# A change to a kernel

A Trainium2 kernel in raw Bass. Each change is traced through the code before it is run; then its result is given, and at the end why.

## The inputs

From the reference program:

~~~python
D_MODEL = 1024
BATCH = 1
SEQ = 128
DEPTH = 1
DEC_BATCH = 1
DEC_SEQ = 512
PAST_LEN = 128
GRID_W = 64
HEAD_DIM = 64
N_HEADS = D_MODEL // 128
N_KV_HEADS = N_HEADS // 4
KV_GROUP = N_HEADS // N_KV_HEADS
ATTN_CH = N_HEADS * HEAD_DIM
KV_CH = N_KV_HEADS * HEAD_DIM
CONV_CH = D_MODEL // 2
CONV_WIDTH = 31
POOL_WINDOWS = (2, 4, 8, 16)
POOL_GROUPS = 4
POOL_CH = D_MODEL // 2
POOL_GROUP_CH = POOL_CH // POOL_GROUPS
FOURIER_HEADS = 4
FOURIER_CH = D_MODEL // 2
FOURIER_HEAD_CH = FOURIER_CH // FOURIER_HEADS
MIX_WIDTH = ATTN_CH + CONV_CH + POOL_CH + FOURIER_CH
IN_COLS = ATTN_CH + 2 * KV_CH + 2 * CONV_CH + POOL_CH + FOURIER_CH
N_EXPERT_GROUPS = 4
EXPERTS_PER_GROUP = 4
N_EXPERTS = N_EXPERT_GROUPS * EXPERTS_PER_GROUP
TOP_K_IN_GROUP = 2
EXPERT_FF = D_MODEL // 4
ROPE_THETA = 10000.0
ROPE_PAIRS_PER_AXIS = HEAD_DIM // 4
Q_BLOCK = 128
EPS = 1e-6
N_MOD = 6
kernel_name = 'hybrid_flow_prefix_trunk_step'
~~~

The reference program's inputs, by name, type and shape:

~~~text
x_prompt: float32 [1, 128, 1024]
x_sample: float32 [1, 512, 1024]
cache_k: float32 [1, 1, 128, 2, 64]
cache_v: float32 [1, 1, 128, 2, 64]
c: float32 [1, 1024]
c_ctx: float32 [1024]
w_ada: float32 [1, 1024, 6144]
b_ada: float32 [1, 6144]
norm_mix: float32 [1, 1024]
norm_ffn: float32 [1, 1024]
w_in: float32 [1, 1024, 2816]
w_out: float32 [1, 2048, 1024]
q_norm: float32 [1, 64]
k_norm: float32 [1, 64]
conv_w: float32 [1, 31, 512]
conv_b: float32 [1, 512]
conv_ln_g: float32 [1, 512]
conv_ln_b: float32 [1, 512]
pool_w: float32 [1, 4, 128, 128]
pool_scale: float32 [1, 512]
router_group_w: float32 [1, 1024, 4]
router_group_b: float32 [1, 4]
router_expert_w: float32 [1, 1024, 16]
router_expert_b: float32 [1, 16]
moe_w_gate: float32 [1, 16, 1024, 256]
moe_w_up: float32 [1, 16, 1024, 256]
moe_w_down: float32 [1, 16, 256, 1024]
final_norm: float32 [1024]
~~~

## The kernel

This version passes the check below. Parts that the changes do not touch are left out, as marked.

~~~python
from contextlib import ExitStack
import numpy as np
import concourse.bass as bass
from concourse import mybir
P = 128
D = 1024
KB = D // P
N_LAT, N_CTX = 512, 128
TOK = N_LAT + N_CTX
TT = TOK // P
LT = N_LAT // P
HEADS, KV, HD = 8, 2, 64
GRP = HEADS // KV
QKV = (HEADS + 2 * KV) * HD
TAPS = 31
HALF = TAPS // 2
CU = HALF + N_LAT + HALF + N_CTX + HALF
CY = N_LAT + HALF + N_CTX
WINDOWS = (2, 4, 8, 16)
PPAD = 8
PU = PPAD + N_LAT + PPAD + N_CTX + PPAD
NE, EPG, NG, FF = 16, 4, 4, 256
CHUNK = 2048
NRAW = 4
EPS = 1e-6
N_ADA = 3 * KB
W_IN = [(0, KB, 768, 256, "u", 0), (0, KB, 1280, 256, "gate", 0), (0, 4, 0, 512, "q", 0), (4, 4, 0, 512, "q", 0), (0, KB, 512, 256, "kv", 0),
        (0, KB, 1024, 256, "u", 2), (0, KB, 1536, 256, "gate", 2), (0, KB, 1792, 256, "pool", 0), (0, KB, 2048, 256, "pool", 2),
        (0, 4, 2304, 512, "fu", 0), (4, 4, 2304, 512, "fu", 0)]
N_WIN = len(W_IN)
WIDE = ("u", "gate", "pool")
HN = N_LAT // 2 + 1
ROW_C, ROW_NMIX, ROW_NFFN, ROW_FIN, ROW_BADA, ROW_CB, ROW_LG, ROW_LB, ROW_PS = 0, 16, 24, 32, 40, 88, 92, 96, 100
N_ROWS = 104
C_ID, C_DCH, C_DPR, C_EDGE, N_CST = 0, 128, 384, 640, 768
R_U, R_TID, R_TRASH, R_E, R_IOTA, R_SUM, N_RT = 0, 128, 133, 136, 152, 168, 188
N_OV = 10
NTILE = NE + N_OV
Q1 = NE // 2
SETS = 3
def build(nc, x_prompt, x_sample, cache_k, cache_v, c, c_ctx, w_ada, b_ada, norm_mix, norm_ffn, w_in, w_out,
# ... lines 42 to 46 left out
    ALU, ACT, AX = mybir.AluOpType, mybir.ActivationFunctionType, mybir.AxisListType
    MUL, ADD, SUB = ALU.mult, ALU.add, ALU.subtract
    STREAM = [("ada", n) for n in range(6)] + [("w_in", 0), ("ada", 6), ("ada", 7), ("w_in", 1)]
# ... lines 50 to 54 left out
    WO_SLOT = [raw_of % NRAW for raw_of in (STREAM.index(("w_in", N_WIN - 2)), STREAM.index(("dft", 0)), STREAM.index(("w_in", N_WIN - 1)), STREAM.index(("ada", N_ADA - 1)))]
    ATT_SLOT, CX_SLOT = WO_SLOT[2], WO_SLOT[3]
    RAW = 16512
    HL = RAW + 32768
    XT = HL + 32768
    R1 = XT + 20480
    R2 = R1 + 40960
    L = R2 + 40960
    SM = L + 40960
    place = [SM]
    def at(name, shape, off, dt=f32):
        return nc.alloc_sbuf_tensor_at(name, [P] + shape, dt, offset=off)
    def small(name, shape, dt=f32):
        n = 4
        for s in shape:
            n *= s
        place[0] += (-place[0]) % 32
        t = at(name, shape, place[0], dt)
        place[0] += n
        return t
# ... lines 75 to 134 left out
    def rsmall(name, shape, dt=f32):
        n = 4
        for s in shape:
            n *= s
        t = at(name, shape, rp[0], dt)
        rp[0] += n + (-n) % 32
        assert rp[0] <= R2 + 40960
        return t
# ... lines 143 to 156 left out
    M_SLOT = [R1 + 8192 * n for n in range(5)] + [R2 + 8192 * n for n in range(4)]
# ... lines 158 to 172 left out
    Y_SLOT = [M_SLOT[n] for n in (0, 1, 2, 6, 7)]
# ... lines 174 to 189 left out
    PS = ctx.enter_context(nc.psum_tensor("ps", [P, 4096], f32))
    def pair(n, w=TOK):
        return PS[:, 1024 * n:1024 * n + w]
    def halves(n):
        return PS[:, 1024 * n:1024 * n + 1024].rearrange("p (h x) -> p h x", h=2)[:, :, 0:TOK // 2]
    def bank(n, a=0, b=512):
        return PS[:, 512 * n + a:512 * n + b]
    def sem(name):
        return ctx.enter_context(nc.semaphore(name))
    def sems(names):
        return [sem(n) for n in names.split()]
    tile_moved = [sem(f"tile_moved{t}") for t in range(TT)]
    raw_in = [sem(f"raw_in{s}") for s in range(NRAW)]
    cst_in, rows_in, tabs_in, poolw_in, cache_in, out_sent, zlist_in, tiles_in, g1_in, rt_in, arow_in = sems(
        "cst_in rows_in tabs_in poolw_in cache_in out_sent zlist_in tiles_in g1_in rt_in arow_in")
    dve_chain, pool_chain = sems("dve_chain pool_chain")
    ones_set, rowsT, vec_made, cond_made, sq_made, var_made, rs_raw, xs_made, xT_ps, xn_made = sems(
        "ones_set rowsT vec_made cond_made sq_made var_made rs_raw xs_made xT_ps xn_made")
    ada_used, ada_clear, a1_made, a1T_ps, gain_made, hf_made, hhi_made, hlo_made = sems(
        "ada_used ada_clear a1_made a1T_ps gain_made hf_made hhi_made hlo_made")
    hi_made, lo_made, win_used, cleared, unit_ps, unit_out, glu_made, conv_made = sems(
        "hi_made lo_made win_used cleared unit_ps unit_out glu_made conv_made")
    qk_sq, qk_var, qk_rsraw, qk_made, pooled_made, arow_step, rows_sent = sems(
        "qk_sq qk_var qk_rsraw qk_made pooled_made arow_step rows_sent")
    sums_ps, mean_read, csq_made, fpq_ps, fpq_made, lnv_made, ln_raw, ln_app, silu_z, cmix_hi, cmix_lo = sems(
        "sums_ps mean_read csq_made fpq_ps fpq_made lnv_made ln_raw ln_app silu_z cmix_hi cmix_lo")
    pm_ps, pm_hi, pm_lo, fm_ps, fm_hi, fm_lo = sems("pm_ps pm_hi pm_lo fm_ps fm_hi fm_lo")
    khi_made, klo_made, v1_made, kT_ps, kT_made = sems("khi_made klo_made v1_made kT_ps kT_made")
    kB_set, qs_hi, qs_lo, qb_ps, qb_made, s_ps, mx_made, tail_made, m_made, st_ps, p_made, pv_step, cx_made = sems(
        "kB_set qs_hi qs_lo qb_ps qb_made s_ps mx_made tail_made m_made st_ps p_made pv_step cx_made")
    rd_made, cn_made, am_hi, am_lo = sems("rd_made cn_made am_hi am_lo")
    wo_hi, wo_lo, wo_used, mo_ps, x2_made = sems(
        "wo_hi wo_lo wo_used mo_ps x2_made")
    h2_gain, h2_made, x2T_ps, x2T_made, lg_ps, wrc_step = sems("h2_gain h2_made x2T_ps x2T_made lg_ps wrc_step")
    gsub_made, gexp_made, A_made, rank_ps, slots_made, hot_made, idx_ps, idx_made, np_made, iota_in = sems(
        "gsub_made gexp_made A_made rank_ps slots_made hot_made idx_ps idx_made np_made iota_in")
    m_in = [sem(f"m_in{n}") for n in range(3 * SETS)]
    hid_made = [sem(f"hid_made{s}") for s in range(SETS)]
    xg_in = [sem(f"xg_in{q}") for q in range(2)]
    y_sent = [sem(f"y_sent{q}") for q in range(2)]
    g_hi, u_hi, gu_split, dh_made, dl_made, xt_ps, xt_hi, xt_lo, gu_ps, sg_made, ht_ps, ht_hi, ht_lo, dn_ps, ys_made, idxc_made = sems(
        "g_hi u_hi gu_split dh_made dl_made xt_ps xt_hi xt_lo gu_ps sg_made ht_ps ht_hi ht_lo dn_ps ys_made idxc_made")
    ya_in = [sem(f"ya_in{t}") for t in range(TT)]
    ya_scaled, x3_made, yo_made = sems("ya_scaled x3_made yo_made")
    wa = w_ada[0].rearrange("(k p) n -> p k n", p=P)
    wi = w_in[0].rearrange("(k p) n -> p k n", p=P)
    wo = w_out[0].rearrange("(k p) n -> p k n", p=P)
    w_g = moe_w_gate[0].rearrange("e (p k) n -> p e k n", p=P)
    w_u = moe_w_up[0].rearrange("e (p k) n -> p e k n", p=P)
    w_d = moe_w_down[0].rearrange("e (f p) n -> p e f n", p=P)
    y_slots = y_rows.rearrange("(p s) n -> p s n", s=NTILE)
    vector_rows = ((ROW_C, c.rearrange("a (r p) -> (a r) p", p=P)),
                   (ROW_C + 8, c_ctx.rearrange("(r p) -> r p", p=P)),
                   (ROW_NMIX, norm_mix.rearrange("a (r p) -> (a r) p", p=P)),
                   (ROW_NFFN, norm_ffn.rearrange("a (r p) -> (a r) p", p=P)),
                   (ROW_FIN, final_norm.rearrange("(r p) -> r p", p=P)),
                   (ROW_BADA, b_ada.rearrange("a (r p) -> (a r) p", p=P)),
                   (ROW_CB, conv_b.rearrange("a (r p) -> (a r) p", p=P)),
                   (ROW_LG, conv_ln_g.rearrange("a (r p) -> (a r) p", p=P)),
                   (ROW_LB, conv_ln_b.rearrange("a (r p) -> (a r) p", p=P)),
                   (ROW_PS, pool_scale.rearrange("a (r p) -> (a r) p", p=P)))
    N_WO = 8
    WO_PART = (2, 3, 0, 1)
    FM_PAIR = (0, 2, 1, 0)
    PM_PAIR = (2, 1, 0, 3)
    def raw_count(n):
        return n % NRAW, 16 * (n // NRAW + 1)
    def wo_count(i):
        s = WO_SLOT[i % NRAW]
        return s, 16 * (len(range(s, len(STREAM), NRAW)) + i // NRAW + 1)
    def wait_raw(eng, what, i):
        s, v = raw_count(STREAM.index((what, i))) if what != "w_out" else wo_count(i)
        eng.wait_ge(raw_in[s], v)
        return raw[s]
    UNITS_OF = [0 if k0 + nk < KB else 2 if what in WIDE else TT for k0, nk, _, _, what, _ in W_IN]
    FIRST_UNIT = [sum(UNITS_OF[:j]) for j in range(N_WIN)]
    N_UNITS = sum(UNITS_OF)
    UNIT_BANK = [0, 2, 4, 0] + [2, 3, 4, 5, 0] + [1, 2, 3, 4, 5] + [0, 2, 4, 0, 2, 4, 0, 2] + [4, 5, 0, 1, 2]
    UNIT_BANKS = [{b, b + 1} if n < 4 or 14 <= n < 22 else {b} for n, b in enumerate(UNIT_BANK)]
    UNIT_WAIT = [max([v + 1 for v in range(u) if UNIT_BANKS[u] & UNIT_BANKS[v]], default=0) for u in range(N_UNITS)]
    def unit_of(what, blk):
        j = [n for n in range(N_WIN) if W_IN[n][4] == what and UNITS_OF[n] and blk - W_IN[n][5] in range(UNITS_OF[n])][0]
        return FIRST_UNIT[j] + blk - W_IN[j][5]
    def wait_lo(eng, j):
        eng.wait_ge(lo_made, j + 1)
    def mixrow(k):
        return mix1[:, k] if k < 4 else mix2[:, k] if k < 8 else mix2[:, k - 8] if k < 12 else mix1[:, k - 8]
    def raw_set(i):
        return i % SETS if isinstance(i, int) else NE % SETS
    def hi_set(i):
        return i % 2 if isinstance(i, int) else 0
    def xt_set(i):
        return i % 2 if isinstance(i, int) else 0
    def set_count(i):
        return i // SETS + 1 if isinstance(i, int) else i - (NE - NE // SETS - 1)
    def load_weights(eng, e, q, m):
        at_e = slice(e, e + 1) if isinstance(e, int) else bass.ds(e, 1)
        src = (w_g, w_u, w_d)[m][:, at_e, :, :].rearrange("p a k n -> p (a k) n")
        eng.dma_start(m_raw[3 * q + m][:, :].rearrange("p (k n) -> p k n", k=KB if m < 2 else 2), src).then_inc(m_in[3 * q + m], 16)
    UNITS = HEADS + KV
    def n_keys(u):
        return 5 if u < HEADS else 1
    def key_count(u, kt):
        return 5 * min(u, HEADS) + max(u - HEADS, 0) + kt
    def slot_count(u, t):
        return LT * min(u, HEADS) + max(u - HEADS, 0) + t
    QB = [("q", 0), ("q", 1), ("q", 2), ("m", 0)]
    for u in range(UNITS):
        QB += [("m", u + 1)] * (u + 1 < UNITS) + [("q", u + 3)] * (u + 3 < UNITS)
    def unit_q(u):
        if u < HEADS:
            return [qs[u % 3][:, t, :, :] for t in range(LT)]
        g = u - HEADS
        return [qc[:, GRP * g + h, :, :] for h in (0, 2, 1, 3)]
    block = ctx.enter_context(nc.Block())
    @block.sync
    def _(sp):
        def chunk(n, src, k):
            s = n % NRAW
            sp.dma_start(raw[s][:, :].rearrange("p (k n) -> p k n", k=k), src).then_inc(raw_in[s], 16)
        def slot_free(n):
            if n < NRAW:
                return
            what, i = STREAM[n - NRAW]
            if what == "ada":
                sp.wait_ge(ada_used, i + 1)
            elif what == "w_in":
                wait_lo(sp, i)
            else:
                sp.wait_ge(fpq_ps, 4)
        def w_out_chunk(i):
            n, cc, s = i // 4, WO_PART[i % 4], WO_SLOT[i % 4]
            if i >= NRAW:
                sp.wait_ge(wo_lo, i - NRAW + 1)
            sp.dma_start(raw[s][:, :].rearrange("p (k n) -> p k n", k=4), wo[:, 4 * cc:4 * cc + 4, n * 512:(n + 1) * 512]).then_inc(raw_in[s], 16)
        for row, src in vector_rows[0:6]:
            sp.dma_start(rows1[row:row + src.shape[0], :], src).then_inc(rows_in, 16)
        sp.wait_ge(rows_in, 16 * 11)
        for t in range(TT):
            sp.dma_start(x[:, t, :], x_sample[0, t * P:(t + 1) * P, :] if t < LT else x_prompt[0]).then_inc(tile_moved[t], 16)
        for n, (what, i) in enumerate(STREAM):
            slot_free(n)
            if what == "ada":
                chunk(n, wa[:, i % KB:i % KB + 1, i // KB * CHUNK:(i // KB + 1) * CHUNK], 1)
            elif what == "w_in":
                k, nk, col, cols = W_IN[i][0:4]
                chunk(n, wi[:, k:k + nk, col:col + cols], nk)
            else:
                chunk(n, dft_d.rearrange("(t p) n -> p t n", p=P), LT)
        sp.wait_ge(qk_made, 1)
        sp.dma_start(new_k[0, 0].rearrange("s h d -> s (h d)"), qkv[:, LT, 512:640]).then_inc(out_sent, 16)
        sp.dma_start(new_v[0, 0].rearrange("s h d -> s (h d)"), qkv[:, LT, 640:768]).then_inc(out_sent, 16)
        wait_lo(sp, N_WIN - 2)
        for cnd in range(2):
            sp.dma_start(frow[cnd:64:32, :], norm_ffn[0].rearrange("(j n) -> j n", j=2)).then_inc(arow_in, 16)
        sp.wait_ge(cleared, 3)
        for g in range(2):
            for cnd in range(2):
                sp.dma_start(brow[cnd:P:32, g, :], b_ada[0, 2 * D + g * CHUNK:2 * D + (g + 1) * CHUNK].rearrange("(j n) -> j n", j=4)).then_inc(arow_in, 16)
        sp.wait_ge(win_used, 2)
        sp.dma_start(ck[:, :], cache_k[0, 0].rearrange("s h d -> s (h d)")).then_inc(cache_in, 16)
        sp.dma_start(cv[:, :], cache_v[0, 0].rearrange("s h d -> s (h d)")).then_inc(cache_in, 16)
        sp.wait_ge(arow_step, 1)
        for g in range(2):
            for cnd in range(2):
                sp.dma_start(mod_rows[cnd, g * CHUNK:(g + 1) * CHUNK].rearrange("(j n) -> j n", j=4), arow[cnd:P:32, g, :]).then_inc(rows_sent, 16)
        sp.wait_ge(unit_ps, N_UNITS)
        sp.dma_start(pool_wt[:, :, :], pool_w[0].rearrange("g c d -> c g d")).then_inc(poolw_in, 16)
        w_out_chunk(0)
        sp.wait_ge(fpq_ps, 4)
        w_out_chunk(1)
        sp.wait_ge(rows_sent, 64)
        sp.wait_ge(pv_step, key_count(UNITS, 0))
        w_out_chunk(2)
        row = mod_rows.rearrange("c (v n) -> c v n", v=4)
        for cnd in range(2):
            sp.dma_start(g1t[:, cnd, :], row[cnd, 0].partition_broadcast(P)).then_inc(g1_in, 16)
        sp.wait_ge(am_lo, 6)
        w_out_chunk(3)
        w_out_chunk(4)
        w_out_chunk(5)
        sp.wait_ge(cmix_lo, 4)
        for cnd in range(2):
            sp.dma_start(sh2t[:, cnd, :], row[cnd, 1].partition_broadcast(P)).then_inc(tiles_in, 16)
            sp.dma_start(gain2t[:, cnd, :], row[cnd, 2].partition_broadcast(P)).then_inc(tiles_in, 16)
        sp.dma_start(fint[:, :], final_norm.partition_broadcast(P)).then_inc(tiles_in, 16)
        sp.dma_start(wr[:, :, 0:4], router_group_w[0].rearrange("(k p) n -> p k n", p=P)).then_inc(rt_in, 16)
        sp.dma_start(wr[:, :, 4:20], router_expert_w[0].rearrange("(k p) n -> p k n", p=P)).then_inc(rt_in, 16)
        sp.dma_start(rt[:, :], rt_d[:, 0:N_RT]).then_inc(rt_in, 16)
        sp.dma_start(rbias[:, 0:4], router_group_b[0].partition_broadcast(P)).then_inc(rt_in, 16)
        sp.dma_start(rbias[:, 4:20], router_expert_b[0].partition_broadcast(P)).then_inc(rt_in, 16)
        w_out_chunk(6)
        w_out_chunk(7)
        sp.wait_ge(mo_ps, 2 * TT)
        sp.dma_start(iota[:, :], rt_d[:, N_RT:N_RT + P]).then_inc(iota_in, 16)
        def store_rows(t):
            sp.wait_ge(h2_made, t + 1)
            sp.dma_start(h2_rows[t * P:(t + 1) * P, :], h2k[t][:, :]).then_inc(tile_moved[t], 16)
        for i in range(SETS):
            for m in range(3):
                load_weights(sp, i, i, m)
            for t in ((0, 1), (2, 3, 4), ())[i]:
                store_rows(t)
        sp.wait_ge(np_made, 1)
        extra = sp.value_load(npi[0:1, 0:1], min_val=1, max_val=N_OV)
        first_e = sp.value_load(tile_e[0:1, NE:NE + 1], min_val=0, max_val=NE - 1)
        for i in range(NE + 2 - SETS):
            if i + SETS <= NE:
                sp.wait_ge(hid_made[raw_set(i)], set_count(i))
                load_weights(sp, i + SETS if i + SETS < NE else first_e, raw_set(i), 0)
                load_weights(sp, i + SETS if i + SETS < NE else first_e, raw_set(i), 1)
            if i >= 1:
                sp.wait_ge(dn_ps, i)
                load_weights(sp, i - 1 + SETS if i - 1 + SETS < NE else first_e, raw_set(i - 1), 2)
        for cnd in range(2):
            sp.dma_start(g2t[:, cnd, :], row[cnd, 3].partition_broadcast(P)).then_inc(g1_in, 16)
        with sp.Fori(0, extra) as r:
            e = sp.value_load(tile_e[0:1, bass.ds(r + (NE + 1), 1)], min_val=0, max_val=NE - 1)
            sp.wait_ge(hid_made[NE % SETS], r + (NE // SETS + 1))
            load_weights(sp, e, NE % SETS, 0)
            load_weights(sp, e, NE % SETS, 1)
            sp.wait_ge(dn_ps, r + (NE + 1))
            load_weights(sp, e, NE % SETS, 2)
        sp.wait_ge(y_sent[1], 16 * Q1)
        sp.wait_ge(y_sent[0], extra * 16 + 16 * Q1)
        for t in range(TT):
            sp.wait_ge(yo_made, t + 1)
            sp.dma_start(y_sample[0, t * P:(t + 1) * P, :] if t < LT else y_prompt[0], yb[t][:, :]).then_inc(tile_moved[t], 16)
        for t in range(TT):
            sp.wait_ge(tile_moved[t], 48)
        sp.wait_ge(rows_sent, 64)
        sp.wait_ge(zlist_in, 16)
        sp.wait_ge(out_sent, 32)
    @block.tensor
    def _(pe):
        pe.wait_ge(cst_in, 16)
        pe.wait_ge(rows_in, 16 * 11)
        idc = cst[:, C_ID:C_ID + P]
        pe.transpose(bank(5, 0, N_ROWS), rows1[0:N_ROWS, :], idc[0:N_ROWS, 0:N_ROWS])
        pe.transpose(bank(5, 128, 128 + 4 * TAPS), rows2[0:4 * TAPS, :], idc[0:4 * TAPS, 0:4 * TAPS]).then_inc(rowsT, 1)
        def transposes():
            for k in range(KB):
                if k == 0:
                    pe.wait_ge(xs_made, TT)
                if k >= 3:
                    pe.wait_ge(xn_made, k - 2)
                for t in range(TT):
                    tr = pe.transpose(pair(k % 3)[:, t * P:(t + 1) * P], xs[:, t, k * P:(k + 1) * P], idc)
                tr.then_inc(xT_ps, 1)
        def ada_chunk(n):
            k, w = n % KB, wait_raw(pe, "ada", n)
            if n == KB:
                pe.wait_ge(ada_clear, 2)
            if n == 2 * KB:
                pe.wait_ge(a1_made, 1)
            for j in range(4):
                mm = pe.matmul(bank(7 if n // KB == 1 else 6)[32 * j:32 * j + 2, :], condT[:, k, :], w[:, 512 * j:512 * (j + 1)], start=(k == 0), stop=(k == KB - 1))
            mm.then_inc(ada_used, 1)
        pe.wait_ge(cond_made, 1)
        pe.wait_ge(ada_clear, 1)
        for n in range(KB):
            ada_chunk(n)
            if n == 4:
                transposes()
        pe.wait_ge(a1_made, 1)
        pe.wait_ge(xn_made, KB)
        for b in range(4):
            tr = pe.transpose(bank(5, b * P, (b + 1) * P), a1q[:, b * P:(b + 1) * P], idc)
        tr.then_inc(a1T_ps, 1)
        def split_mm(out, wh, wl, mh, ml, first, last):
            pe.matmul(out, wh, mh, start=first, stop=False)
            pe.matmul(out, wh, ml, start=False, stop=False)
            return pe.matmul(out, wl, mh, start=False, stop=last)
        for j, (k0, nk, _, cols, what, _) in enumerate(W_IN):
            wait_lo(pe, j)
            hi = w_hi[j % 2][:, :].rearrange("p (k n) -> p k n", k=nk)
            lo = w_lo[j % 2][:, :].rearrange("p (k n) -> p k n", k=nk)
            ends = k0 + nk == KB
            for v in range(2 if what in WIDE else TT):
                u = FIRST_UNIT[j] + v
                if UNIT_WAIT[u] and k0 == 0:
                    pe.wait_ge(unit_out, UNIT_WAIT[u])
                for k in range(nk):
                    first, last = k0 + k == 0, k0 + k == KB - 1
                    if u == 0:
                        pe.wait_ge(hlo_made, k + 1)
                    if what in WIDE:
                        out = halves(UNIT_BANK[u] // 2)
                        wh, wl = hi[:, k, v * P:(v + 1) * P], lo[:, k, v * P:(v + 1) * P]
                        for c in range(2):
                            tok = slice(c * TOK // 2, (c + 1) * TOK // 2)
                            pe.matmul(out[:, c], wh, hT[:, k, 0, tok], start=first, stop=False)
                            pe.matmul(out[:, c], wh, hT[:, k, 1, tok], start=False, stop=False)
                        for c in range(2):
                            tok = slice(c * TOK // 2, (c + 1) * TOK // 2)
                            mm = pe.matmul(out[:, c], wl, hT[:, k, 0, tok], start=False, stop=last)
                    else:
                        tok = slice(v * P, (v + 1) * P)
                        out = bank(UNIT_BANK[u], 0, cols)
                        mm = split_mm(out, hT[:, k0 + k, 0, tok], hT[:, k0 + k, 1, tok], hi[:, k, :], lo[:, k, :], first, last)
                if ends:
                    mm.then_inc(unit_ps, 1)
            if not ends:
                mm.then_inc(win_used, 1)
            for n in range(KB + 2 * j, min(KB + 2 * j + 2, N_ADA)):
                ada_chunk(n)
        pe.wait_ge(unit_out, N_UNITS)
        def over_channels(out, row):
            for a, b in ((0, 512), (512, CY)):
                mm = pe.matmul(out[:, a:b], ones[:, :], row[:, a:b], start=True, stop=True)
            return mm
        table = wait_raw(pe, "dft", 0)[:, :].rearrange("p (t n) -> p t n", t=LT)
        def keys_T(kt):
            if kt == 0:
                pe.wait_ge(arow_step, 3)
            pe.wait_ge(klo_made, kt + 1)
            if kt >= 2:
                pe.wait_ge(kT_made, kt - 1)
            for n in range(4):
                hl, j = n // 2, n % 2
                tr = pe.transpose(bank(6 + kt % 2, n * P, (n + 1) * P), ks[kt % 2][:, hl, j, :, :].rearrange("p a d -> p (a d)").bitcast(f32), ident[:, :])
            tr.then_inc(kT_ps, 1)
        for h in range(4):
            if h == 3:
                pe.wait_ge(fpq_made, 1)
            out = pair((1 + h) % 3, D).rearrange("p (a n) -> p a n", a=2)
            for t in range(LT):
                chans = fu[:, t, h * P:(h + 1) * P]
                pe.matmul(out[:, 0, 0:HN], chans, table[:, t, 0:HN], start=(t == 0), stop=(t == LT - 1))
                pe.matmul(out[:, 1, 0:HN - 2], chans, table[:, t, HN:N_LAT], start=(t == 0), stop=(t == LT - 1))
            for part in range(2):
                mm = pe.matmul(out[:, part, HN:HN + P], fu[:, LT, h * P:(h + 1) * P], cst[:, C_DPR + part * P:C_DPR + (part + 1) * P], start=True, stop=True)
            mm.then_inc(fpq_ps, 1)
            if h == 0:
                pe.wait_ge(arow_step, 1)
                for g in range(2):
                    for b in range(4):
                        tr = pe.transpose(bank(6 + g, b * P, (b + 1) * P), arow[:, g, b * P:(b + 1) * P], ident[:, :])
                tr.then_inc(arow_step, 1)
            else:
                keys_T(2 * h - 2)
                keys_T(2 * h - 1)
        for h in range(4):
            pe.wait_ge(fpq_made, (3, 3, 4, 4)[h])
            if h == 3:
                pe.wait_ge(fm_lo, 1)
            out = pair(FM_PAIR[h])
            for a, b in ((0, N_LAT), (N_LAT, TOK)):
                pe.matmul(out[:, a:b], cst[:, C_DCH:C_DCH + P], fpq[:, h, 0, a:b], start=True, stop=False)
                mm = pe.matmul(out[:, a:b], cst[:, C_DCH + P:C_DCH + 2 * P], fpq[:, h, 1, a:b], start=False, stop=True)
            mm.then_inc(fm_ps, 1)
        pe.wait_ge(poolw_in, 16)
        pe.wait_ge(pooled_made, 1)
        for g in range(4):
            if g < 3:
                pe.wait_ge(fm_lo, g + 2)
            else:
                pe.wait_ge(kT_made, 6)
            out = pair(PM_PAIR[g])
            pe.matmul(out[:, 0:N_LAT], pool_wt[:, g, :], pool_u[:, g, PPAD:PPAD + N_LAT], start=True, stop=True)
            pe.matmul(out[:, N_LAT:TOK], pool_wt[:, g, :], pool_u[:, g, 2 * PPAD + N_LAT:2 * PPAD + TOK], start=True, stop=True).then_inc(pm_ps, 1)
        pe.wait_ge(pm_lo, 1)
        def to_rows(what, u):
            n = QB.index((what, u))
            if n:
                pe.wait_ge(qb_made, n)
            pe.wait_ge(qs_lo, (u if u < 3 else u + 1) + 1 if u < HEADS else 4) if what == "q" else pe.wait_ge(m_made, u + 1)
            for j, q in enumerate(unit_q(u)):
                tr = pe.transpose(bank(5, j * P, (j + 1) * P), q.rearrange("p a d -> p (a d)").bitcast(f32), ident[:, :])
            tr.then_inc(qb_ps, 1)
        def scores(u, t):
            n = slot_count(u, t)
            pe.wait_ge(qb_made, QB.index(("q", u)) + 1)
            if n >= 2:
                pe.wait_ge(mx_made, n - 1)
            if u < HEADS:
                g, q = u // GRP, qT[u % 4][:, t * P:(t + 1) * P]
                if u and t == 0:
                    pe.wait_ge(tail_made, u)
                pe.matmul(bank(2, t * P, (t + 1) * P), q, kH[:, g, 512:640], start=True, stop=True)
                mm = pe.matmul(bank(n % 2), q, kH[:, g, 0:512], start=True, stop=True)
            else:
                g = u - HEADS
                for j in range(GRP):
                    mm = pe.matmul(bank(n % 2, j * P, (j + 1) * P), qT[u % 4][:, j * P:(j + 1) * P], kH[:, g, 640:768], start=True, stop=True)
            mm.then_inc(s_ps, 1)
        def scores_T(u, kt):
            n = key_count(u, kt)
            g, key = (u // GRP, kt * P) if u < HEADS else (u - HEADS, 5 * P)
            if kt == 0:
                pe.wait_ge(qb_made, QB.index(("m", u)) + 1)
            if n >= 2:
                pe.wait_ge(p_made, n - 1)
            pe.matmul(bank(3 + n % 2), kH[:, g, key:key + P], qT[u % 4][:, :], start=True, stop=False)
            pe.matmul(bank(3 + n % 2), kB[:, g, key:key + P], qT2[u % 2][:, :], start=False, stop=True).then_inc(st_ps, 1)
        def values(u, kt):
            n = key_count(u, kt)
            pe.wait_ge(p_made, n + 1)
            if kt == 0 and u >= 2:
                pe.wait_ge(cx_made, u - 1)
            out = bank(6 + u % 2)
            if u < HEADS:
                o = u % 2
                mm = pe.matmul(out, v1[:, kt, u // GRP, o:o + 2, :].rearrange("p a d -> p (a d)"), pb[n % 6][:, :], start=(kt == 0), stop=(kt == 4))
            else:
                for o in range(2):
                    half = slice(o * 256, (o + 1) * 256)
                    mm = pe.matmul(out[:, half], v1[:, 5, u - HEADS, o:o + 2, :].rearrange("p a d -> p (a d)"), pb[n % 6][:, half], start=True, stop=True)
            mm.then_inc(pv_step, 1)
        for u in range(3):
# ... lines 600 to 623 left out
        def rows_T(t):
            pe.wait_ge(x2_made, TT + t + 1)
            if t == 2 or t == 3:
                pe.wait_ge(x2T_made, t - 1)
            out = pair((2, 3, 2, 3, 0)[t], D)
            for k in range(KB):
                tr = pe.transpose(out[:, k * P:(k + 1) * P], x[:, t, k * P:(k + 1) * P], ident[:, :])
            tr.then_inc(x2T_ps, 1)
        def logits(a, b):
            pe.wait_ge(x2T_made, b)
            for h in range(2):
                for j in range(4):
                    k = 4 * h + j
                    mm = pe.matmul(pair(1)[32 * j:32 * j + 32, a * P:b * P], wrc[:, k, a // LT, :], x2T[:, k, a * P:b * P], start=(h == 0), stop=(h == 1))
            mm.then_inc(lg_ps, 1)
        def logits_by_token(t):
            return pe.matmul(bank(4, 20 * t, 20 * t + 20), lgT[:, t * P:(t + 1) * P], rt[:, R_SUM:R_SUM + 20], start=True, stop=True)
        for i in range(N_WO):
            n, cc = i // 4, WO_PART[i % 4]
# ... lines 643 to 669 left out
            if i == 5:
                pe.wait_ge(wrc_step, 1)
                pe.matmul(bank(5, 0, 40), ones[:, :], shs[:, :, :].rearrange("p c n -> p (c n)"), start=True, stop=True).then_inc(wrc_step, 1)
        for t in range(2, TT):
            rows_T(t)
# ... lines 675 to 683 left out
        used = AA[:, :, :, :].rearrange("p t g e -> p (t g e)")
        pe.matmul(bank(1, 0, TT * NE), rt[:, R_U:R_U + P], used, start=True, stop=True)
        pe.matmul(bank(1, 128, 128 + TT * NE), ones[:, :], used, start=True, stop=True).then_inc(rank_ps, 1)
        pe.wait_ge(hot_made, 1)
        for n in range(2 * TT):
            a, t = n // TT, n % TT
            mm = pe.matmul(bank(0, 0, NTILE + 2), lane_hot[:, a, t, :], tile_row[:, a, t, :], start=(n == 0), stop=(n == 2 * TT - 1))
        mm.then_inc(idx_ps, 1)
        def tokens(i, q, count):
            pe.wait_ge(xg_in[q], count)
            if not isinstance(i, int) or i >= 2:
                pe.wait_ge(xt_lo, i)
            out = pair(3 if isinstance(i, int) and i == 1 else 0, D)
            if isinstance(i, int) and i == 0:
                pe.wait_ge(idx_made, 1)
            rows = xg[q][:, :].rearrange("p (c k) -> p k c", k=KB)
            for k in range(KB):
                tr = pe.transpose(out[:, k * P:(k + 1) * P], rows[:, k], ident[:, :])
            tr.then_inc(xt_ps, 1)
        def gate_up(i):
            q, s = hi_set(i), raw_set(i)
            pe.wait_ge(gu_split, i * 2 + 2)
            pe.wait_ge(xt_lo, i + 1)
            out = bank(2 + q)
            for k in range(KB):
                pe.matmul(out, xt_h[q][:, k, :], gu_hi[q][:, k, :], start=(k == 0), stop=False)
                for u in range(2):
                    pe.matmul(out[:, u * FF:(u + 1) * FF], xt_h[q][:, k, :], gu_lo[s][u][:, k, :], start=False, stop=False)
                mm = pe.matmul(out, xt_l[q][:, k, :], gu_hi[q][:, k, :], start=False, stop=(k == KB - 1))
            mm.then_inc(gu_ps, 1)
        def hidden_T(i):
            pe.wait_ge(hid_made[raw_set(i)], set_count(i))
            if not isinstance(i, int) or i >= 1:
                pe.wait_ge(ht_lo, i)
            for f in range(2):
                tr = pe.transpose(bank(4, f * P, (f + 1) * P), hid[:, f * P:(f + 1) * P], ident[:, :])
            tr.then_inc(ht_ps, 1)
        def down(i):
            q, s = hi_set(i), raw_set(i)
            pe.wait_ge(ht_lo, i + 1)
            pe.wait_ge(dl_made, i + 1)
            if not isinstance(i, int) or i >= 1:
                pe.wait_ge(ys_made, i)
            for f in range(2):
                for n in range(2):
                    half = slice(n * 512, (n + 1) * 512)
                    mm = split_mm(bank(6 + n), ht_h[q][:, f, :], ht_l[q][:, f, :], d_hi[q][:, f, half], d_lo[s][:, f, half], f == 0, f == 1)
            mm.then_inc(dn_ps, 1)
# ... lines 732 to 750 left out
    def _(act):
        act.dma_start(cst[:, C_ID:C_ID + P], cst_d[:, C_ID:C_ID + P]).then_inc(cst_in, 16)
        for row, src in vector_rows[6:10]:
            act.dma_start(rows1[row:row + src.shape[0], :], src).then_inc(rows_in, 16)
        act.dma_start(rows2[0:4 * TAPS, :], conv_w[0].rearrange("w (r p) -> (w r) p", p=P)).then_inc(rows_in, 16)
        act.dma_start(cst[:, P:N_CST], cst_d[:, P:N_CST]).then_inc(tabs_in, 16)
        act.wait_ge(vec_made, 1)
# ... lines 758 to 767 left out
        def split_hi(j):
            if j >= 2:
                if UNITS_OF[j - 2] == 0:
                    act.wait_ge(win_used, 1 if j - 2 < 8 else 2)
                else:
                    act.wait_ge(unit_ps, FIRST_UNIT[j - 2] + UNITS_OF[j - 2])
            act.activation(w_hi[j % 2][:, :], wait_raw(act, "w_in", j)[:, :], ACT.Copy).then_inc(hi_made, 1)
# ... lines 775 to 818 left out
        def keys_out(kt):
            act.wait_ge(kT_ps, kt + 1)
            act.activation(kH[:, :, kt * P:(kt + 1) * P], bank(6 + kt % 2, 0, 256).rearrange("p (j s) -> p j s", j=KV), ACT.Copy)
            act.activation(kB[0:HD, :, kt * P:(kt + 1) * P], bank(6 + kt % 2, 256, 512)[0:HD, :].rearrange("p (j s) -> p j s", j=KV), ACT.Copy).then_inc(kT_made, 1)
# ... lines 823 to 825 left out
        def key_high(kt):
            ksrc = ck[:, :] if kt == 0 else qkv[:, kt - 1, 512:640]
            if kt >= 2:
                act.wait_ge(kT_ps, kt - 1)
            act.activation(ks[kt % 2][:, 0, :, :, :], ksrc.rearrange("p (j d) -> p j d", j=KV).unsqueeze(2).broadcast_to([P, KV, 2, HD]),
                           ACT.Copy).then_inc(khi_made, 1)
        def spectrum(h):
            act.wait_ge(fpq_ps, h + 1)
            got = pair((1 + h) % 3, D).rearrange("p (a n) -> p a n", a=2)
            act.activation(fpq[:, h, 0, 0:HN], got[:, 0, 0:HN], ACT.Copy)
            act.activation(fpq[:, h, 1, 1:HN - 1], got[:, 1, 0:HN - 2], ACT.Copy)
            act.activation(fpq[:, h, 0, HN:N_LAT], got[:, 0, HN - 2:0:-1], ACT.Copy)
            act.activation(fpq[:, h, :, N_LAT:TOK], got[:, :, HN:HN + P], ACT.Copy)
            act.activation(fpq[:, h, 1, HN:N_LAT], got[:, 1, HN - 3::-1], ACT.Copy, scale=-1.0).then_inc(fpq_made, 1)
# ... lines 840 to 856 left out
        def queries_hi(u):
            if u >= 3:
                act.wait_ge(qb_ps, QB.index(("m", u - 3)) + 1)
            act.activation(qs[u % 3][:, :, 0, :], qkv[:, 0:LT, u * HD:(u + 1) * HD], ACT.Copy).then_inc(qs_hi, 1)
        def rows_out(what, u):
            act.wait_ge(qb_ps, QB.index((what, u)) + 1)
            act.activation((qT[u % 4] if what == "q" else qT2[u % 2])[:, :], bank(5), ACT.Copy).then_inc(qb_made, 1)
        def probs(u, kt):
            n = key_count(u, kt)
            act.wait_ge(st_ps, n + 1)
            if n >= 6:
                act.wait_ge(pv_step, n - 5)
            act.activation(pb[n % 6][:, :], bank(3 + n % 2), ACT.Exp, scale=HD ** -0.5).then_inc(p_made, 1)
# ... lines 870 to 884 left out
        def attn_hi(e):
            act.wait_ge(cn_made, e + 1)
            if e < 4:
                act.activation(mix1[:, e, 0, 0:N_LAT], cx[:, :], ACT.Copy).then_inc(am_hi, 1)
            else:
                g = e - 4
                act.activation(mix1[:, 2 * g:2 * g + 2, 0, N_LAT:TOK], cxp[g][:, :].rearrange("p (b q) -> p b q", b=2), ACT.Copy).then_inc(am_hi, 1)
# ... lines 892 to 952 left out
        def silu(blk):
            act.wait_ge(ln_app, blk + 1)
            for a, b, o in ((0, N_LAT, 0), (N_LAT, TOK, HALF)):
                act.activation(zc[blk][:, a:b], cy[:, blk, a + o:b + o], ACT.Silu, bias=vec[:, ROW_LB + blk:ROW_LB + blk + 1],
                               scale=vec[:, ROW_LG + blk:ROW_LG + blk + 1]).then_inc(silu_z, 1)
# ... lines 958 to 962 left out
        def square(n, t):
            act.wait_ge(x2_made, TT * n + t + 1)
            if n or t >= 2:
                act.wait_ge(sq_made, TT + TT * n + t - 1)
            act.activation(sq_out[(TT * n + t) % 2][:, :], x[:, t, n * 512:(n + 1) * 512], ACT.Square, accum_out=ss[:, TT * n + t:TT * n + t + 1]).then_inc(sq_made, 1)
        def root(a, b, count):
            act.wait_ge(var_made, count)
            act.activation(rs_x[:, a:b], var_x[:, a:b], ACT.Sqrt).then_inc(rs_raw, 1)
        def rows_out_T(t):
            act.wait_ge(x2T_ps, t + 1)
            act.activation(x2T[:, :, t * P:(t + 1) * P], pair((2, 3, 2, 3, 0)[t], D).rearrange("p (k n) -> p k n", k=KB), ACT.Copy).then_inc(x2T_made, 1)
        def logits_out(n, a, b):
            act.wait_ge(lg_ps, n)
            act.activation(lgT[:, a * P:b * P], pair(1)[:, a * P:b * P], ACT.Copy).then_inc(x2T_made, 1)
# ... lines 977 to 995 left out
        def gate_up_hi(i, u):
            q, s = hi_set(i), raw_set(i)
            act.wait_ge(m_in[3 * s + u], 16 * set_count(i))
            act.activation(gu_hi[q][:, :, u * FF:(u + 1) * FF], m_raw[3 * s + u][:, :].rearrange("p (k n) -> p k n", k=KB),
                           ACT.Copy).then_inc((g_hi, u_hi)[u], 1)
        def down_hi(i):
            q, s = hi_set(i), raw_set(i)
            act.wait_ge(m_in[3 * s + 2], 16 * set_count(i))
            act.activation(d_hi[q][:, :, :].rearrange("p f n -> p (f n)"), m_raw[3 * s + 2][:, :], ACT.Copy).then_inc(dh_made, 1)
# ... lines 1005 to 1017 left out
        def tokens_hi(i):
            act.wait_ge(xt_ps, i + 1)
            act.activation(xt_h[xt_set(i)][:, :, :].rearrange("p k n -> p (k n)"), pair(3 if isinstance(i, int) and i == 1 else 0, D), ACT.Copy).then_inc(xt_hi, 1)
        def silu_gate(i):
            act.wait_ge(gu_ps, i + 1)
            act.activation(sg[:, :], bank(2 + hi_set(i), 0, FF), ACT.Silu).then_inc(sg_made, 1)
        def hidden_hi(i):
            act.wait_ge(ht_ps, i + 1)
            act.activation(ht_h[hi_set(i)][:, :, :].rearrange("p f n -> p (f n)"), bank(4, 0, FF), ACT.Copy).then_inc(ht_hi, 1)
        def out_rows(i):
            q = i % 2 if isinstance(i, int) else 0
            act.wait_ge(dn_ps, i + 1)
            if not isinstance(i, int):
                act.wait_ge(y_sent[0], i * 16 - 16 * (NE - Q1))
            elif i >= 2:
                act.wait_ge(y_sent[q], 16 * (i // 2))
            act.activation(ys[q][:, :], pair(3, D), ACT.Copy).then_inc(ys_made, 1)
            act.wait_ge(ys_made, i + 1)
            at_i = slice(i, i + 1) if isinstance(i, int) else bass.ds(i, 1)
            act.dma_start(y_slots[:, at_i, :].rearrange("p a n -> p (a n)"), ys[q][:, :]).then_inc(y_sent[q], 16)
# ... lines 1038 to 1063 left out
        def scale_first(t):
            act.wait_ge(ya_in[t], 32)
            act.activation(ya[t][:, :], ya[t][:, :], ACT.Copy, scale=gates[:, 0, t:t + 1]).then_inc(ya_scaled, 1)
        def roots(n, b):
            act.wait_ge(var_made, 4 + n)
            act.activation(rs_x[:, 3 * n:b], var_x[:, 3 * n:b], ACT.Sqrt).then_inc(rs_raw, 1)
# ... lines 1070 to 1082 left out
    def _(pool):
        def link(ins, n=[0]):
            ins.then_inc(pool_chain, 1)
            n[0] += 1
            pool.wait_ge(pool_chain, n[0])
# ... lines 1088 to 1098 left out
        for g, w in enumerate(WINDOWS):
# ... lines 1100 to 1111 left out
            assert a <= PPAD and b >= PU - PPAD
            for q, (e, left) in enumerate(((PPAD, True), (PPAD + N_LAT, False), (2 * PPAD + N_LAT, True), (2 * PPAD + TOK, False))):
                n = w // 2
                e0 = e if left else e - n
# ... lines 1116 to 1136 left out
        def gather(i):
            pool.indirect_dma_start(xg[i % 2][:, :], None, h2_rows, bass.IndirectOffsetOnAxis(ap=idx[:, i:i + 1], axis=0)).then_inc(xg_in[i % 2], 16)
# ... lines 1139 to 1163 left out
    def _(dve):
        def link(ins, n=[0]):
            ins.then_inc(dve_chain, 1)
            n[0] += 1
            dve.wait_ge(dve_chain, n[0])
        def newton(y, v, tmp):
            link(dve.tensor_tensor(tmp, y, y, MUL))
            link(dve.tensor_tensor(tmp, tmp, v, MUL))
            link(dve.tensor_scalar(tmp, tmp, -0.5, 1.5, MUL, ADD))
            link(dve.tensor_tensor(y, y, tmp, MUL))
        def refine(y, v, tmp):
            link(dve.reciprocal(y, y))
            newton(y, v, tmp)
# ... lines 1177 to 1190 left out
        def split_lo(j):
            dve.wait_ge(hi_made, j + 1)
            dve.tensor_tensor(w_lo[j % 2][:, :], raw[raw_count(STREAM.index(("w_in", j)))[0]][:, :], w_hi[j % 2][:, :].bitcast(f32), SUB).then_inc(lo_made, 1)
# ... lines 1194 to 1201 left out
        def modulate(k):
            if k >= 2:
                dve.wait_ge(hlo_made, k - 1)
            for cnd, (a, b) in enumerate(((0, N_LAT), (N_LAT, TOK))):
                ins = dve.tensor_scalar(hf[k % 2][:, a:b], xn[:, k, a:b], gain1[:, k, cnd:cnd + 1], mods[:, k, cnd:cnd + 1], MUL, ADD)
            ins.then_inc(hf_made, 1)
# ... lines 1208 to 1213 left out
        def glu(blk):
            dve.wait_ge(unit_out, unit_of("gate", blk) + 1)
            link(dve.tensor_tensor(cu[:, blk, HALF:HALF + N_LAT], cu[:, blk, HALF:HALF + N_LAT], gate_s[blk % 2][:, 0:N_LAT], MUL))
            dve.tensor_tensor(cu[:, blk, 2 * HALF + N_LAT:2 * HALF + TOK], cu[:, blk, 2 * HALF + N_LAT:2 * HALF + TOK],
                              gate_s[blk % 2][:, N_LAT:TOK], MUL).then_inc(glu_made, 1)
        taps = [(blk, i) for blk in range(4) for i in range(TAPS)]
        def conv(count):
            for _ in range(count):
                blk, i = taps.pop(0)
                w = tapw[:, 4 * i + blk:4 * i + blk + 1]
# ... lines 1224 to 1237 left out
        def squares_sum():
            for t in range(TT):
                dve.wait_ge(qk_sq, t + 1)
                link(dve.tensor_reduce(ss_qk[:, 10 * t:10 * t + 10], qsq[t][:, :].rearrange("p (h d) -> p h d", d=HD), AX.X, ADD))
            dve.tensor_scalar(ss_qk[:, :], ss_qk[:, :], 1.0 / HD, EPS, MUL, ADD).then_inc(qk_var, 1)
# ... lines 1243 to 1325 left out
        def queries_lo(u):
            dve.wait_ge(qs_hi, u + 1 if u < 3 else u + 2)
            dve.tensor_tensor(qs[u % 3][:, :, 1, :], qkv[:, 0:LT, u * HD:(u + 1) * HD], qs[u % 3][:, :, 0, :].bitcast(f32), SUB).then_inc(qs_lo, 1)
# ... lines 1329 to 1343 left out
        def negated(u):
            m = ss_qk[:, 4 * u:4 * u + 4]
            if u < HEADS:
                m, hi, lo = m.unsqueeze(2), qs[u % 3][:, :, 1, 0:1], qs[u % 3][:, :, 1, 1:2]
            else:
                m = m.rearrange("p (o b) -> p o b", o=2).unsqueeze(3)
                rows = qc[:, GRP * (u - HEADS):GRP * (u - HEADS) + GRP, 1, 0:2].rearrange("p (b o) x -> p o b x", o=2)
                hi, lo = rows[:, :, :, 0:1], rows[:, :, :, 1:2]
            link(dve.tensor_scalar(hi, m, -1.0, None, MUL))
            dve.scalar_tensor_tensor(out=lo, in0=m, scalar=-1.0, in1=hi.bitcast(f32), op0=MUL, op1=SUB).then_inc(m_made, 1)
        def width(e):
            return N_LAT if e < 4 else 256
        def inverse(e, half):
            dve.wait_ge(cx_made, 2 * e + 2 if e < 4 else e + 5)
            cols = slice(half * width(e) // 2, (half + 1) * width(e) // 2)
            d = dn if e < 4 else dnp[e - 4]
            dve.reciprocal(d[:, cols], d[:, cols]).then_inc(rd_made, 1)
        def normal(e):
            dve.wait_ge(rd_made, 2 * e + 2)
            c, d = (cx, dn) if e < 4 else (cxp[e - 4], dnp[e - 4])
            dve.tensor_tensor(c[:, :], c[:, :], d[:, :], MUL).then_inc(cn_made, 1)
        def attn_lo(e):
            dve.wait_ge(am_hi, e + 1)
            if e < 4:
                hi, lo, src = mix1[:, e, 0, 0:N_LAT], mix1[:, e, 1, 0:N_LAT], cx[:, :]
            else:
                g = e - 4
                hi, lo = (mix1[:, 2 * g:2 * g + 2, hl, N_LAT:TOK] for hl in range(2))
                src = cxp[g][:, :].rearrange("p (b q) -> p b q", b=2)
            dve.tensor_tensor(lo, src, hi.bitcast(f32), SUB).then_inc(am_lo, 1)
# ... lines 1374 to 1446 left out
        def mixed(n, t):
            dve.wait_ge(mo_ps, TT * n + t + 1)
            half = slice(n * 512, (n + 1) * 512)
            b = bank((2 + 5 * n + t) % 8)
            link(dve.tensor_tensor(b, b, g1t[:, 0 if t < LT else 1, half], MUL))
            dve.tensor_tensor(x[:, t, half], x[:, t, half], b, ADD).then_inc(x2_made, 1)
        def variance(a, b):
            dve.wait_ge(sq_made, 2 * TT + b)
            link(dve.tensor_tensor(ss[:, a:b], ss[:, a:b], ss[:, TT + a:TT + b], ADD))
            dve.tensor_scalar(var_x[:, a:b], ss[:, a:b], 1.0 / D, EPS, MUL, ADD).then_inc(var_made, 1)
        def modulated(t):
            cnd = 0 if t < LT else 1
            dve.wait_ge(h2_gain, t + 1)
            dve.scalar_tensor_tensor(out=h2k[t][:, :], in0=h2k[t][:, :], scalar=rs_x[:, t:t + 1], in1=sh2t[:, cnd, :], op0=MUL, op1=ADD).then_inc(h2_made, 1)
        def gained(t):
            dve.wait_ge(wo_used, 6)
            dve.tensor_tensor(h2k[t][:, :], x[:, t, :], gain2t[:, 0 if t < LT else 1, :], MUL).then_inc(h2_gain, 1)
# ... lines 1464 to 1494 left out
        def first_of(dst, flags):
            link(dve.scalar_tensor_tensor(out=flags[:, :, :], in0=flags[:, :, :], scalar=-16.0, in1=rt[:, R_E:R_E + EPG].unsqueeze(1).broadcast_to([P, TT, EPG]), op0=MUL, op1=ADD))
            link(dve.tensor_reduce(top[:, :], flags[:, :, :], AX.X, ALU.min))
            link(dve.tensor_tensor(dst[:, :, :], flags[:, :, :], wide(top), ALU.is_equal))
        def wide(v, n=4):
            return v[:, 0:TT].unsqueeze(2).broadcast_to([P, TT, n])
# ... lines 1501 to 1590 left out
        def gate_up_lo(i, u):
            q, s = hi_set(i), raw_set(i)
            dve.wait_ge((g_hi, u_hi)[u], i + 1)
            dve.tensor_tensor(gu_lo[s][u][:, :, :], m_raw[3 * s + u][:, :].rearrange("p (k n) -> p k n", k=KB),
                              gu_hi[q][:, :, u * FF:(u + 1) * FF].bitcast(f32), SUB).then_inc(gu_split, 1)
        def tokens_lo(i):
            q = xt_set(i)
            dve.wait_ge(xt_hi, i + 1)
            dve.tensor_tensor(xt_l[q][:, :, :].rearrange("p k n -> p (k n)"), pair(3 if isinstance(i, int) and i == 1 else 0, D),
                              xt_h[q][:, :, :].rearrange("p k n -> p (k n)").bitcast(f32), SUB).then_inc(xt_lo, 1)
        def hidden(i):
            dve.wait_ge(sg_made, i + 1)
            dve.tensor_tensor(hid[:, :], sg[:, :], bank(2 + hi_set(i), FF, 2 * FF), MUL).then_inc(hid_made[raw_set(i)], 1)
        def hidden_lo(i):
            q = hi_set(i)
            dve.wait_ge(ht_hi, i + 1)
            dve.tensor_tensor(ht_l[q][:, :, :].rearrange("p f n -> p (f n)"), bank(4, 0, FF),
                              ht_h[q][:, :, :].rearrange("p f n -> p (f n)").bitcast(f32), SUB).then_inc(ht_lo, 1)
        def down_lo(i):
            q, s = hi_set(i), raw_set(i)
            dve.wait_ge(dh_made, i + 1)
            dve.tensor_tensor(d_lo[s][:, :, :].rearrange("p f n -> p (f n)"), m_raw[3 * s + 2][:, :],
                              d_hi[q][:, :, :].rearrange("p f n -> p (f n)").bitcast(f32), SUB).then_inc(dl_made, 1)
# ... lines 1614 to 1638 left out
        def combine(t):
            cnd = 0 if t < LT else 1
            dve.wait_ge(g1_in, 64)
            dve.wait_ge(ya_scaled, t + 1)
            link(dve.scalar_tensor_tensor(out=ya[t][:, :], in0=yb[t][:, :], scalar=gates[:, 1, t:t + 1], in1=ya[t][:, :], op0=MUL, op1=ADD))
            link(dve.tensor_tensor(ya[t][:, :], ya[t][:, :], g2t[:, cnd, :], MUL))
            dve.tensor_tensor(x[:, t, :], x[:, t, :], ya[t][:, :], ADD).then_inc(x3_made, 1)
        def variances(n, b):
            dve.wait_ge(sq_made, 3 * TT + b)
            dve.tensor_scalar(var_x[:, 3 * n:b], ss[:, 3 * n:b], 1.0 / D, EPS, MUL, ADD).then_inc(var_made, 1)
        def factors(n, b):
            dve.wait_ge(rs_raw, 4 + n)
            refine(rs_x[:, 3 * n:b], var_x[:, 3 * n:b], nw[:, 3 * n:b])
        def finish(t):
            dve.scalar_tensor_tensor(out=yb[t][:, :], in0=x[:, t, :], scalar=rs_x[:, t:t + 1], in1=fint[:, :], op0=MUL, op1=MUL).then_inc(yo_made, 1)
# ... lines 1654 to 1699 left out
_INS = ['x_prompt', 'x_sample', 'cache_k', 'cache_v', 'c', 'c_ctx', 'w_ada', 'b_ada', 'norm_mix', 'norm_ffn', 'w_in',
# ... lines 1701 to 1703 left out
_OUTS = [(1, N_CTX, D), (1, N_LAT, D), (1, 1, N_CTX, KV, HD), (1, 1, N_CTX, KV, HD)]
def kernel(**inputs):
# ... lines 1706 to 1710 left out
    for name, a in [(n, inputs[n]) for n in _INS] + list(tables.items()):
        a = np.ascontiguousarray(a)
        arrays[f"in_{name}_dram"] = a
        args.append(nc.dram_tensor(f"in_{name}_dram", a.shape, mybir.dt.from_np(a.dtype), kind="ExternalInput").ap())
    for i, shape in enumerate(_OUTS):
        args.append(nc.dram_tensor(f"out_{i}_dram", shape, mybir.dt.float32, kind="ExternalOutput").ap())
    for name, shape, dt in (("mod_rows", (2, 4 * D), mybir.dt.float32), ("h2_rows", (TOK + P, D), mybir.dt.float32),
                            ("y_rows", (P * NTILE, D), mybir.dt.float32)):
        args.append(nc.dram_tensor(name, shape, dt, kind="Internal").ap())
# ... lines 1720 to 1723 left out
~~~

## The check

Each version is built for the chip and then run in the instruction-level simulator with its race detector on. The run must end, and the outputs must be finite and agree with the reference within bounds. A version can fail by a data race, a semaphore race, a deadlock, NaN or inf, wrong values, a read of memory that it has not written, or a refusal by the build. The simulator fills memory that was never written with NaN and refuses most reads of bytes that still belong to an earlier tile. The race detector takes semaphore waits and drains, with what follows from them, as order. Queue order serves between TensorE's matmuls and transposes, except in the row-tile case below; on another engine it does not order a compute instruction's write after an earlier compute instruction's read, whatever the distance. It also counts as data races, when nothing orders them, two engines on one PSUM bank and 32-partition quadrant, reads included; two matmuls from different row tiles of one tiling mode into one bank and quadrant; and two Pool instructions in which different Q7 cores both read or both write the same 16 partitions, the cores being counted from each operand's start partition. A wait on an engine's compute instruction covers its earlier compute instructions. Most reads of SBUF or PSUM bytes last written under another tensor's name are refused, padding included.

## Change 1, to the kernel above

~~~diff
--- before.py
+++ after.py
@@ -324,7 +324,6 @@
             sp.dma_start(raw[s][:, :].rearrange("p (k n) -> p k n", k=4), wo[:, 4 * cc:4 * cc + 4, n * 512:(n + 1) * 512]).then_inc(raw_in[s], 16)
         for row, src in vector_rows[0:6]:
             sp.dma_start(rows1[row:row + src.shape[0], :], src).then_inc(rows_in, 16)
-        sp.wait_ge(rows_in, 16 * 11)
         for t in range(TT):
             sp.dma_start(x[:, t, :], x_sample[0, t * P:(t + 1) * P, :] if t < LT else x_prompt[0]).then_inc(tile_moved[t], 16)
         for n, (what, i) in enumerate(STREAM):
@@ -427,6 +426,10 @@
         idc = cst[:, C_ID:C_ID + P]
         pe.transpose(bank(5, 0, N_ROWS), rows1[0:N_ROWS, :], idc[0:N_ROWS, 0:N_ROWS])
         pe.transpose(bank(5, 128, 128 + 4 * TAPS), rows2[0:4 * TAPS, :], idc[0:4 * TAPS, 0:4 * TAPS]).then_inc(rowsT, 1)
+        def busy_first(count, b):
+            for n in range(count):
+                pe.matmul(bank(b, 256, 384), idc, idc, start=True, stop=True)
+        busy_first(26, 5)
         def transposes():
             for k in range(KB):
                 if k == 0:
@@ -449,6 +452,8 @@
         pe.wait_ge(ada_clear, 1)
         for n in range(KB):
             ada_chunk(n)
+            if n < 4:
+                busy_first(4, 5)
             if n == 4:
                 transposes()
         pe.wait_ge(a1_made, 1)
@@ -456,6 +461,7 @@
         for b in range(4):
             tr = pe.transpose(bank(5, b * P, (b + 1) * P), a1q[:, b * P:(b + 1) * P], idc)
         tr.then_inc(a1T_ps, 1)
+        busy_first(10, 4)
         def split_mm(out, wh, wl, mh, ml, first, last):
             pe.matmul(out, wh, mh, start=first, stop=False)
             pe.matmul(out, wh, ml, start=False, stop=False)
~~~

### Trace

1. Hunks in order.
   - Hunk 1 removes `sp.wait_ge(rows_in, 16 * 11)` ahead of the `x` loads on the sync queue.
   - Hunk 2 adds `busy_first(count, b)`, which writes `bank(b, 256, 384)` from `idc` by `idc`, and calls it as `busy_first(26, 5)` right after the transpose that increments `rowsT`.
   - Hunk 3 adds `busy_first(4, 5)` after `ada_chunk(n)` for n = 0..3.
   - Hunk 4 adds `busy_first(10, 4)` after `tr.then_inc(a1T_ps, 1)`.
   - No added matmul increments a semaphore.

2. Hunk 1: did the wait protect the `x` loads? The loads write `x[:, t, :]` and increment `tile_moved[t]`, each a semaphore of its own. The printed final count `sp.wait_ge(tile_moved[t], 48)` still matches three DMAs of 16. The row loads total six on sync, four on scalar and one `rows2`, that is 11 × 16 = 176. The tensor queue still has its own `pe.wait_ge(rows_in, 16 * 11)` before reading the rows. Because 176 is the full count, partial completions cannot satisfy it. The addresses of `rows1` and `x` are among lines left out (partly left out: constants), so their overlap is not judged. On the printed lines this hunk is a change of issue time only.

3. Legality of the new matmul. `idc = cst[:, C_ID:C_ID + P]` is 128 by 128 and is loaded under `cst_in`, awaited by `pe.wait_ge(cst_in, 16)`. The load of `cst[:, P:N_CST]` touches columns from 128 on, which are other columns. The output is 128 fp32 columns, 512 bytes, inside one bank. Operand shapes match, and `start=True, stop=True` overwrites. This closes with no refusal.

4. Hunk 2, the columns. The two transposes write bank 5 at columns 0..103 and 128..251 (4 × 31 = 124). The filler writes 256..383, so no byte overlaps. Does `start=True` harm the transposed data? The Trainium skill's PSUM page says a first matmul clears only written-bits over the bank, not data. Nothing accumulates onto the transposes, so the values survive.

5. Hunk 2, the bank. Can another engine be in bank 5 meanwhile? The second transpose carries `.then_inc(rowsT, 1)`, and the rows it makes must leave PSUM to become `vec` and `tapw`. `act.wait_ge(vec_made, 1)` and later uses such as `vec[:, ROW_LB + blk:...]` show that they do. The copying line is left out, but GpSimd and DMA cannot read PSUM, so the reader is VectorE or ScalarE, and it can start at `rowsT` = 1.
   The tensor queue issues filler 0 through filler 25 directly after that transpose, with no wait between. First trip: filler 0 writes bank 5 while the reader is released. A middle trip, filler 13, is the same. Filler 25 is also unordered against the copy.
   The next tensor waits are `cond_made` and `ada_clear`, after all 26. The `rowsT` increment covers the transposes, not later matmuls, and the reader has nothing later to wait on from the fillers, as they increment nothing. The filler output covers all 128 partitions, hence every quadrant the reader touches. The Trainium skill's PSUM page states that different addresses in one bank and quadrant still collide. The check counts this as a data race. The suspicion leads to a failure.

6. Hunk 3. Fillers for n = 0..3 follow `pe.wait_ge(cond_made, 1)`. `condT` presumably comes from `vec`, so the vector copy may have finished by then; the lines in between are left out. `ada_chunk` writes bank 6, a different bank. `transposes()` runs at n = 4, so `pair(2)`, banks 4 and 5, is first written after the last of these fillers, on the same queue with the same row tile. Nothing printed adds another fault here.

7. Hunk 4. Bank 4 was last used by `pair(2)` at k = 2 and 5. `pe.wait_ge(xn_made, KB)` precedes the a1 transposes and covers their reader. The a1 results lie in bank 5, while the ten fillers write bank 4. The first projection on bank 4 is unit 2, with `start` at its first block and the same queue order. This closes without a conflict.

8. Weighing. Step 5 is met first, near the start of the tensor stream: bank 5 is written by 26 unordered matmuls while the `rowsT` consumer reads it. Since order alone is judged, it does not depend on timing. The copying line is unseen, which leaves a small doubt. The forecast is a data race through a PSUM bank conflict.

Verdict before the run: it fails with a data race (chance of passing: 6 in 100).

### Result

The version failed with a data race.

~~~text
PsumBankConflict: PSUM bank conflict (core 0): DVE READ(ps) and the earlier PE WRITE(ps) both use PSUM bank 5, partitions 0-31, and nothing orders them: the earlier instruction is PE instruction #11 and engine DVE is only synchronized with PE instructions through #2.
Prior Instruction I-578 :  PE Matmult out=[dt.float32@ps_set+2816:[[4096, 128], [1, 128]]] in=[dt.float32@cst_82_set:[[768, 128], [1, 128]], dt.float32@cst_82_set:[[768, 128], [1, 128]]] start_tensor_calc=True stop_tensor_calc=True tile_size=(128, 128) tile_position=(0, 0) 
Current Instruction I-5330 : DVE TensorCopy wait:S[rowsT]>=1 out=[dt.float32@vec_237_set:[[104, 128], [1, 104]]] in=[dt.float32@ps_set+2560:[[4096, 128], [1, 104]]]  update:S[dve_chain]++1
~~~

## Trying a fix

Step 5 found it: the DVE TensorCopy into `vec_237` waits only for `rowsT`, covering PE #2, while filler PE #11 writes bank 5. The 26 fillers need bank 4, unused by printed early code; the `busy_first(4, 5)` calls likewise lack a printed order against that bank's copies.

~~~diff
--- before.py
+++ after.py
@@ -430,5 +430,5 @@
             for n in range(count):
                 pe.matmul(bank(b, 256, 384), idc, idc, start=True, stop=True)
-        busy_first(26, 5)
+        busy_first(26, 4)
         def transposes():
             for k in range(KB):
@@ -454,5 +454,5 @@
             ada_chunk(n)
             if n < 4:
-                busy_first(4, 5)
+                busy_first(4, 4)
             if n == 4:
                 transposes()
~~~

Bank 5 now holds only the transposes when DVE copies it. `pair(2)` first writes bank 4 at k = 2 of `transposes()`, later on the same queue and with the same tile position, so that reader's wait covers the fillers. No count changes. The remaining risk is a left-out early use of bank 4 by ScalarE or VectorE, or a fault from the removed sync wait that this one hid; both look unlikely. Chance of passing: 86 in 100.

The patched version passed the check.

The run confirms that no conflict remains with both early calls in bank 4, a choice that rested on left-out lines; the patched version was not run on a chip. The patch cures the fault, adds no wait and keeps every filler. "The 26 fillers need bank 4" is too strong: placed ahead of the two row transposes, they would be covered by `rowsT` even in bank 5. Moving `busy_first(4, 5)` was not tested alone.

## Why change 1 failed

The check wants two engines that use one bank and 32-partition quadrant to be ordered, as the Trainium skill's PSUM page also advises. Before the change, the next TensorE write to bank 5 came in `transposes()`, behind the waits on `cond_made`, `ada_clear` and `xs_made`. That page measured a TensorE write overlapping a VectorE read there as error 1004 with wrong data read; a chip is exposed if the two overlap in time.

The trace in hindsight. Step 5 decided it, and it holds. It left the reader open between VectorE and ScalarE, as the copying line is left out; the message settles it as VectorE. Step 6 rested on a guess, "presumably comes from `vec`", and on unseen copies; whether the four-matmul fillers in bank 5 also conflicted stays open, as the run stopped at the earlier pair and the repair moved both calls. Step 2 left the addresses of `rows1` and `x` unjudged; the patched version keeps the removed wait out and the bank 4 fillers of step 7 in, so the check met no fault in either.

To carry over. When filler matmuls are added after a TensorE instruction whose semaphore releases a PSUM reader, check that they use another bank or quadrant than the reader, or are ordered against it by a wait or by coming before the instruction that carries the increment. Disjoint columns do not help, and the earlier increment does not cover later matmuls.
